# A change to a kernel

A Trainium2 kernel in raw Bass. Each change is traced through the code before it is run; then its result is given, and at the end why.

## The inputs

From the reference program:

~~~python
D_MODEL = 1024
BATCH = 1
SEQ = 256
DEPTH = 1
DEC_BATCH = 1
DEC_SEQ = 1024
PAST_LEN = 128
GRID_W = 64
NA_HEADS = 8
NA_HEAD_DIM = 64
NA_WIDTH = NA_HEADS * NA_HEAD_DIM
NA_KH_MAX = 8
NA_KW = 16
HG_HEADS = 4
HG_HEAD_DIM = 128
HG_WIDTH = HG_HEADS * HG_HEAD_DIM
HG_CHUNK = 64
N_EXPERTS = 16
EC_FACTOR = 2
D_FF = 2 * D_MODEL
IN_WIDTH = 3 * NA_WIDTH + 5 * HG_WIDTH + 2 * D_MODEL
ALPHA = (2 * DEPTH) ** 0.25
BETA = (8 * DEPTH) ** -0.25
LN_EPS = 1e-5
RMS_EPS = 1e-6
NEG_BIG = -1e30
F_MIN = 1e-30
kernel_name = 'hybrid_na_hgrn2_ec_encoder'
_drawn_inputs = setup_inputs
def setup_inputs(seed: int = 0) -> dict:
    key = jax.random.key(seed)
    ks = jax.random.split(key, 21)
    nrm = lambda k, shape, s: jax.random.normal(k, shape, jnp.float32) * s
    return {
        'x_prompt': nrm(ks[0], (BATCH, SEQ, D_MODEL), 1.0),
        'x_sample': nrm(ks[1], (DEC_BATCH, DEC_SEQ, D_MODEL), 1.0),
        'ln_in_g': 1.0 + nrm(ks[2], (D_MODEL,), 0.02),
        'ln_in_b': nrm(ks[3], (D_MODEL,), 0.02),
        'w_in': nrm(ks[4], (DEPTH, D_MODEL, IN_WIDTH), D_MODEL ** -0.5),
        'na_rpb': nrm(ks[5], (DEPTH, NA_HEADS, 2 * NA_KH_MAX - 1, 2 * NA_KW - 1), 0.1),
        'hg_lb_fwd': nrm(ks[6], (DEPTH, HG_WIDTH), 0.1),
        'hg_lb_bwd': nrm(ks[7], (DEPTH, HG_WIDTH), 0.1),
        'hg_norm_g': 1.0 + nrm(ks[8], (DEPTH, HG_WIDTH), 0.02),
        'w_branch_na': nrm(ks[9], (DEPTH, NA_WIDTH, D_MODEL), NA_WIDTH ** -0.5),
        'w_branch_hg': nrm(ks[10], (DEPTH, HG_WIDTH, D_MODEL), HG_WIDTH ** -0.5),
        'w_out': nrm(ks[11], (DEPTH, D_MODEL, D_MODEL), BETA * D_MODEL ** -0.5),
        'ln1_g': 1.0 + nrm(ks[12], (DEPTH, D_MODEL), 0.02),
        'ln1_b': nrm(ks[13], (DEPTH, D_MODEL), 0.02),
        'w_router': nrm(ks[14], (DEPTH, D_MODEL, N_EXPERTS), D_MODEL ** -0.5),
        'w_gate_e': nrm(ks[15], (DEPTH, N_EXPERTS, D_MODEL, D_FF), D_MODEL ** -0.5),
        'w_up_e': nrm(ks[16], (DEPTH, N_EXPERTS, D_MODEL, D_FF), D_MODEL ** -0.5),
        'w_down_e': nrm(ks[17], (DEPTH, N_EXPERTS, D_FF, D_MODEL), BETA * D_FF ** -0.5),
        'ln2_g': 1.0 + nrm(ks[18], (DEPTH, D_MODEL), 0.02),
        'ln2_b': nrm(ks[19], (DEPTH, D_MODEL), 0.02),
    }
def setup_inputs(seed=0):
    import zlib
    import numpy as np
    out = dict(_drawn_inputs(seed))
    spreads = {}
    factors = {'ln_in_b': 2.685,
     'na_rpb': 8.0,
     'hg_norm_g': 8.0,
     'ln1_g': 2.685,
     'ln2_g': 8.401,
     'ln2_b': 8.245,
     'ln1_b': 3.423}
    for name, (base, spread) in spreads.items():
        noise = np.random.default_rng([zlib.crc32(name.encode()), seed]).standard_normal(out[name].shape)
        drawn = base * np.exp(spread * noise) if base else spread * noise
        out[name] = __import__('jax').numpy.asarray(drawn.astype(out[name].dtype))
    for name, factor in factors.items():
        out[name] = (out[name] * factor).astype(out[name].dtype)
    return out
~~~

## The kernel

This version passes the check below. Parts that the changes do not touch are left out, as marked.

~~~python
import math
from contextlib import ExitStack
import concourse.bass as bass
from concourse import mybir
F32 = mybir.dt.float32
F32R = mybir.dt.float32r
I32 = mybir.dt.int32
U32 = mybir.dt.uint32
U8 = mybir.dt.uint8
ACT = mybir.ActivationFunctionType
ALU = mybir.AluOpType
AX = mybir.AxisListType
P = 128
D = 1024
KD = D // P
SEQS = ((0, 256), (256, 1024))
T = 1280
NT = T // P
GRID_W = 64
NA_HEADS, NA_DIM = 8, 64
KH, KW = 8, 16
HG_HEADS = 4
NAW = NA_HEADS * NA_DIM
HGW = HG_HEADS * P
IN_W = 3 * NAW + 5 * HGW + 2 * D
COL_Q, COL_K, COL_V = 0, NAW, 2 * NAW
COL_HQ, COL_ZF, COL_ZB, COL_I, COL_G = (3 * NAW + n * HGW for n in range(5))
COL_GATE = 3 * NAW + 5 * HGW
NE = 16
CAPS = (2 * 256 // NE, 2 * 1024 // NE)
TOK = CAPS[0] + CAPS[1]
FF = 2 * D
# ... lines 33 to 35 left out
NEG_BIG = -1e30
F_MIN = 1e-30
SLAB = 512
NSLAB = IN_W // SLAB
class Steps:
    def __init__(self, per):
        self.per, self.base, self.n = per, 0, 0
    def round(self, r):
        assert self.n in (0, self.per), (self.n, self.per)
        self.base, self.n = r * self.per, 0
    def next(self):
        self.n += 1
        return self.base + self.n
class Stage:
# ... lines 50 to 53 left out
    def sb(self, name, shape, dt=F32):
        return self.ctx.enter_context(self.nc.sbuf_tensor(f"{self.name}_{name}", shape, dt))
    def ps(self, name, shape, dt=F32):
        return self.ctx.enter_context(self.nc.psum_tensor(f"{self.name}_{name}", shape, dt))
    def sem(self, name):
        self.semaphores.append(self.nc.alloc_semaphore(f"{self.name}_{name}"))
        return self.semaphores[-1]
    def sems(self, name, n):
        return [self.sem(f"{name}{i}") for i in range(n)]
# ... lines 63 to 68 left out
def in_steps(eng, parts):
    last = max(lag for lag, _ in parts)
# ... lines 71 to 74 left out
    first = (last + 1) // 2
    for n in range(2 * first):
        step(n // 2, n % 2)
    with eng.Fori(first, NT // 2) as i:
# ... lines 79 to 82 left out
def rows_of(vector_ap, n):
    return bass.AP(vector_ap.tensor, offset=vector_ap.offset, ap=[[0, P], [1, n]])
def stage_consts(nc, ident):
    with ExitStack() as ctx:
        s = Stage(nc, ctx, "const")
        zeroed, made = s.sem("zeroed"), s.sem("made")
        with nc.Block() as block:
            @block.gpsimd
            def _(pool):
                nc.gpsimd.memset(ident[:], 0.0).then_inc(zeroed, 1)
                pool.wait_ge(zeroed, 1)
# ... lines 94 to 99 stand in the diff
LATER = (8, 9, 10, 11)
TOKENS = ((0, 512), (512, 512), (1024, 256))
def stage_front(nc, ident, x, g, b, xln, w_in, h, hT, qk, xs, ws, xT_hi, xT_lo, room, carry,
                stored, bias_on_pool, load_pair):
    NB, XB = len(stored), 3
    units = []
    for j, slab in enumerate(ORDER):
        if slab in TURNED + HALVED:
            units += [(j, n, (c, a, count)) for n, (c, (a, count)) in
                      enumerate((c, part) for c in range(SLAB // P) for part in TOKENS)]
        else:
            units += [(j, t, None) for t in range(NT)]
    N = len(units)
    first = [next(i for i, unit in enumerate(units) if unit[0] == j) for j in range(len(ORDER))] + [N]
    split = [ORDER[j] in HALVED for j, _, _ in units]
    slot = [sum(1 + half for half in split[:i]) for i in range(N + 1)]
    pair_at = first[-2] + 2
    assert set(HALVED) < set(ORDER[:-1]) and len(ORDER) % 2 == 0
    high = {slot[i] for i in range(N) if split[i]}
    LATE = len(LATER) * KD
    assert ORDER[0] not in TURNED + HALVED and NT + 2 * LATE + 2 <= N and 2 * NT + 3 * (2 * NT - 1) < N
    with ExitStack() as ctx:
# ... lines 122 to 134 left out
        g_ready, b_ready, half_made = (s.sem(n) for n in ("g_ready", "b_ready", "half_made"))
        measured, var_ready, var_eps, rstd_ready, centred, y_ready, y_turned, x_hi, x_lo = (s.sem(n) for n in (
            "measured", "var_ready", "var_eps", "rstd_ready", "centred", "y_ready", "y_turned", "x_hi", "x_lo"))
        x_ready, y_stored, xs_stored = s.sems("x_ready", XB), s.sems("y_stored", 2), s.sem("xs_stored")
        w_ready, w_hi_done, w_lo_done = s.sems("w_ready", 2), s.sem("w_hi_done"), s.sem("w_lo_done")
        late_ready, late_hi, late_lo, late_stored = (s.sem(n) for n in (
            "late_ready", "late_hi", "late_lo", "late_stored"))
        mm_done, copied = s.sem("mm_done"), s.sems("copied", NB)
# ... lines 143 to 147 left out
        def width(i):
# ... lines 149 to 156 left out
        with nc.Block() as block:
            @block.sync
            def _(sp):
# ... lines 160 to 171 left out
                def store_xs(n):
# ... lines 173 to 175 left out
                    sp.dma_start(xs[t, :, v], (xT_hi, xT_lo)[v][:, :, rows(t)].bitcast(F32)).then_inc(xs_stored, 16)
                def load_late(n):
                    if n >= 1:
                        sp.wait_ge(late_lo, n)
                    at = LATER[n // KD] * SLAB
# ... lines 181 to 184 left out
                def store(i):
                    j, t, turned = units[i]
                    for m in range(slot[i], slot[i + 1]):
# ... lines 188 to 193 left out
                        elif turned:
                            c, a, count = turned
                            at = (ORDER[j] - TURNED[0]) * SLAB + c * P
# ... lines 197 to 301 left out
            def _(act):
# ... lines 303 to 323 left out
                def evict(i):
# ... lines 325 to 331 left out
                    src = acc[i % NB][:, 0:width(i)]
# ... lines 333 to 356 left out
            def _(dve):
# ... lines 358 to 379 left out
                def centre(t):
                    dve.wait_ge(var_ready, t + 1)
                    nc.vector.scalar_tensor_tensor(x_in[t % XB], x_in[t % XB], mv[:, t % 2, 0:1], g_all, ALU.subtract,
                                                   ALU.mult).then_inc(centred, 1)
                def shift(t):
# ... lines 385 to 389 left out
                    nc.vector.scalar_tensor_tensor(y[t % 2], x_in[t % XB], rstd[:, t % 2:t % 2 + 1], b_all, ALU.mult,
                                                   ALU.add).then_inc(y_ready, 1)
# ... lines 392 to 398 left out
                def evict(i):
# ... lines 400 to 407 left out
                    src = acc[i % NB][:, 0:width(i)]
# ... lines 409 to 412 left out
                    else:
                        nc.vector.tensor_copy(out[:, n, 0:width(i)], src).then_inc(copied[n], 1)
# ... lines 415 to 438 left out
                for i in range(NT, N):
                    j, t, _ = units[i]
                    if 4 <= t < 6 and j + 1 < len(ORDER):
                        weight_lo(j + 1, t - 4)
                    if i % 2 or split[i]:
                        evict(i)
# ... lines 445 to 503 stand in the diff
    return on_pool
def load_heads_of(sp, qk, hp, q, k_hi, k_lo, done):
    for u in range(2):
        head = slice((2 * hp + u) * NA_DIM, (2 * hp + u + 1) * NA_DIM)
        for half in range(2):
            part = slice(half * NA_DIM, (half + 1) * NA_DIM)
            sp.dma_start(q[part, u, :].bitcast(F32), qk[0, half, head, :]).then_inc(done, 16)
# ... lines 511 to 546 stand in the diff
                def load_qk(hp):
# ... lines 548 to 555 stand in the diff
                load_v(0)
                load_qk(1)
                load_v(1)
                for hp in range(2, NA_HEADS // 2):
                    sp.wait_ge(pv_done, (hp - 1) * PAIRS)
                    load_qk(hp)
                    load_v(hp)
                    store(hp - 2)
                load_filler(sp)
                sp.wait_ge(qk_done, (NA_HEADS // 2 - 1) * N)
                load_first_head(sp)
                for hp in range(NA_HEADS // 2 - 2, NA_HEADS // 2):
                    store(hp)
# ... lines 569 to 632 stand in the diff
                        if j < G // 2:
                            scores(2 * j + u)
                        if 2 <= j < G // 2 + 2:
                            turn(2 * (j - 2) + u)
                    if j >= 3:
                        values(j - 3)
# ... lines 639 to 676 stand in the diff
                    if j >= 4:
                        copy_o(j - 4)
                    if 1 <= j < G // 2 + 1:
                        invert(j - 1)
                        norm(2 * j - 2)
                    if j < G // 2:
                        bias(2 * j + 1)
                    if 1 <= j < G // 2 + 1:
                        norm(2 * j - 1)
# ... lines 686 to 702 stand in the diff
                        copy_p(g - 4)
                    if g < G:
                        exp(g)
# ... lines 706 to 710 left out
def stage_recurrence(nc, ident, h, hT, xs, ws, lb, lb_in, o, room, carry, filling, o_stored,
                     head_in, aT_stored, load_first_weights):
    assert all(first % P == 0 and tokens % P == 0 for first, tokens in SEQS)
    starts = {first // P for first, _ in SEQS}
    ends = {(first + tokens) // P - 1 for first, tokens in SEQS}
# ... lines 716 to 718 left out
    WS = 3
    NR = 3
    MASKS = 1 + 2 * LEVELS
    SETUP, PER = 5 + 2 + 3 + MASKS, 3 * 2
    U = len(LATER) * NT
    HERE = U - TAIL
    fw, fx, fw_in, fx_in, fx_half, f_copied, f_stored = filling
# ... lines 726 to 732 stand in the diff
        W = s.sb("W", [P, WS, 2, T])
        qi = room[:, 0:2 * T].rearrange("p (d t) -> p d t", d=2)
        kiT = room[:, 2 * T:4 * T].rearrange("p (d c t) -> p d c t", d=2, c=NT)
        S = s.sb("S", [P, 2, NT, P])
        A = room[:, 4 * T:5 * T]
        mask = s.sb("mask", [P, LEVELS, 4 * P], U8)
        cols_i, rows_i, xor_i = (W[:, 0, 0, n * 512:(n + 1) * 512].bitcast(I32) if n < 2 else
                                 W[:, 0, 1, 0:512].bitcast(I32) for n in range(3))
        below = W[:, 0, 1, 512:1024]
# ... lines 742 to 744 left out
        fout = [room[:, 5 * T:5 * T + SLAB], s.sb("fout", [P, SLAB])[:]]
        ring = [s.ps(f"ring{m}", [P, 512]) for m in range(NR)]
        l_ps = [s.ps(f"l{m}", [P, 512]) for m in range(NG)]
        f_acc = [s.ps(f"facc{m}", [P, SLAB]) for m in range(2)]
        k_in, q_in, v_in = ([first, s.sem(name)] for first, name in zip(head_in, ("k_in1", "q_in1", "v_in1")))
        (iota_done, q_done, z_done, clamped, ln_done, scanned, dec_done, pool_d, dve_d,
         exp_done, w_ready, qi_done, ki_turned, ki_copied, l_mm, a_done, ds_mm, s_made, o_mm, o_copied,
         chain, lb_ready) = (s.sem(n) for n in (
# ... lines 753 to 755 left out
        z_opened, a_opened, k_scaled = s.sem("z_opened"), s.sem("a_opened"), s.sem("k_scaled")
# ... lines 757 to 799 left out
        with nc.Block() as block:
            @block.sync
            def _(sp):
# ... lines 803 to 824 left out
                def store_unit(i):
                    sp.wait_ge(f_copied, i + 1)
                    at = LATER[i // NT] * SLAB
# ... lines 828 to 878 left out
            def _(pe):
                done = [0]
                def fill(point):
# ... lines 882 to 899 left out
                def head(hd, w):
# ... lines 901 to 913 left out
                    def pairs(n):
                        for g, (a, count) in enumerate(CHUNK_GROUPS):
# ... lines 916 to 919 left out
                            for c in range(count):
                                cols = slice((a + c) * P, (a + c + 1) * P)
# ... lines 922 to 959 left out
                    for g, (a, count) in enumerate(CHUNK_GROUPS):
                        for c in range(a, a + count):
                            to = ring[g % NR][:, (c - a) * P:(c - a + 1) * P]
                            cols = slice(c * P, (c + 1) * P)
# ... lines 964 to 1211 left out
SAMPLE_ROWS, PROMPT_ROW = 32 + NE, 64
AFF_ROWS, AFF_COLS = PROMPT_ROW + NE, SEQS[1][1] // 2
def aff_place(t):
    at = t * P - SEQS[1][0]
# ... lines 1216 to 1218 left out
MIX_ORDER = [*range(SEQS[0][1] // P, NT), *range(SEQS[0][1] // P)]
# ... lines 1220 to 1223 left out
    assert r not in JOINT_ROUNDS or row.shape[0] == AFF_ROWS
    lanes, cols = slice(0, row.shape[0]), slice(first_col + 8 * r, first_col + 8 * r + 8)
# ... lines 1226 to 1241 left out
        s.sb("head", [P, 16])
# ... lines 1243 to 1246 left out
        nmax, total, inv = (s.sb(n, [P, 1]) for n in ("nmax", "total", "inv"))
# ... lines 1248 to 1263 left out
        lg, at = small[:, 0:NE], small[0:AFF_ROWS, P:2 * P]
# ... lines 1265 to 1866 left out
        half, r = divmod(n, SESSION)
        kind, part = divmod(r, KPARTS)
        src, row, col = (w_gate, w_up)[kind], e * D + part * PER * P, half * D
    else:
        src, row, col = w_down, e * FF + (n - INS) * PER * P, 0
    sp.dma_start(ring[g % RAW][:].rearrange("p (k n) -> p k n", n=D),
                 src[row:row + PER * P, col:col + D].rearrange("(k p) n -> p k n", p=P)).then_inc(w_ready[g % RAW], 16)
def stage_experts(nc, ident, x1, w_gate, w_up, w_down, affT, best, at, gates, picks, gates4, picks4, y, raw, low, between,
# ... lines 1875 to 1877 left out
    (_, n_prompt), (first_sample, n_sample) = SEQS
    assert AFF_COLS == n_sample // 2 and n_prompt <= AFF_COLS and EARLY_PICKS <= 3 * JOINT_ROUNDS[0]
    joint_cols = slice(CP + 8 * JOINT_ROUNDS[0], CP + 8 * JOINT_ROUNDS[0] + CP)
    prompt = slice(PROMPT_ROW, AFF_ROWS)
    PICKS = 3 * CS // 8 - 1
    with ExitStack() as ctx:
        s = Stage(nc, ctx, "moe")
        high, hdn, xT, rows_s, rows_p, xT_p = between
# ... lines 1886 to 1894 left out
        total, minus_mean, square_sum, var, rstd = (s.sb(n, [P, NORM_BUFS]) for n in (
            "total", "minus_mean", "square_sum", "var", "rstd"))
# ... lines 1897 to 1901 left out
        taken, first = s.sb("taken", [P, 2, NE]), s.sb("first", [P, NE], U8)
# ... lines 1903 to 1945 left out
        with nc.Block() as block:
# ... lines 1947 to 2266 left out
            def _(act):
# ... lines 2268 to 2311 left out
                def total_of(j):
                    u, lanes, x = norm_rows(j)
# ... lines 2314 to 2318 left out
                def squares_of(j):
                    u, lanes, x = norm_rows(j)
# ... lines 2321 to 2364 left out
            def _(dve):
                def split(g, parts=range(PER)):
                    dve.wait_ge(prompt_mm, g // SESSION + 1)
                    for k in parts:
                        dve.wait_ge(hi_done, 2 * g + k + 1)
                        cols = slice(k * D, (k + 1) * D)
# ... lines 2371 to 2390 left out
                def centre_tile(j):
                    u, lanes, x = norm_rows(j)
# ... lines 2393 to 2397 left out
                def scale_tile(j):
                    u, lanes, x = norm_rows(j)
# ... lines 2400 to 2403 left out
                def add_rows(half, n, count):
# ... lines 2405 to 2407 left out
                    rows, cols, lanes = (rows_p, rows_s)[n], slice(half * COLS, (half + 1) * COLS), slice(0, CAPS[n])
# ... lines 2409 to 2416 left out
                def gather_stats(n):
                    lanes = slice(0, CAPS[n])
                    dve.wait_ge(row_measured, 2 * n + 2)
                    nc.vector.bn_aggr(row_mv[lanes, n], row_stats[lanes, n]).then_inc(row_mv_ready, 1)
                def centre_rows(n):
                    rows, lanes = (rows_p, rows_s)[n], slice(0, CAPS[n])
# ... lines 2423 to 2425 left out
                def scale_rows(n):
                    rows, lanes = (rows_p, rows_s)[n], slice(0, CAPS[n])
# ... lines 2428 to 2455 left out
                def list_sample():
# ... lines 2457 to 2468 left out
                    nc.vector.tensor_tensor(first[:], tp_s[:, 0, 0:NE], taken[:, 0, :], ALU.is_ge).then_inc(made, 1)
                    dve.wait_ge(made, 6)
                    for x in (1, 0):
                        nc.vector.copy_predicated(taken[:, x, :], first[:], tp_s[:, x, 0:NE]).then_inc(made, 1)
# ... lines 2473 to 2479 left out
                for n in range(EARLY_PICKS, PICKS):
# ... lines 2481 to 2484 left out
                    pick(nc, n, affT[0:rows, :], best, at, CP).then_inc(chosen, 1)
# ... lines 2486 to 2536 left out
def build(nc, x, ln_in_g, ln_in_b, w_in, rpb, lb_fwd, lb_bwd, norm_g, w_na, w_hg, w_out, ln1_g, ln1_b, w_router,
          w_gate, w_up, w_down, ln2_g, ln2_b, out):
    def scratch(name, shape):
        return nc.dram_tensor(name, shape, F32).ap()
    xln, h, aT, o = scratch("xln", [T, D]), scratch("h", [T, IN_W]), scratch("aT", [NAW, T]), scratch("o", [T, HGW])
# ... lines 2542 to 2548 stand in the diff
        stage_consts(nc, ident)
        ctx.enter_context(nc.sbuf_tensor("side_pad", [P, 24], F32, side="right"))
# ... lines 2551 to 2557 stand in the diff
            pairs = bias.enter_context(ExitStack())
            carry = pairs.enter_context(nc.sbuf_tensor("carry", [P, 2 * KD * SLAB], F32R, side="right"))
            pair, pair_in = carry[:, 0:6 * T].rearrange("p (n u t) -> p n u t", n=3, u=2), b.sem("pair_in")
            pair = [pair[:, n] for n in range(3)]
            with ExitStack() as front:
# ... lines 2563 to 2572 stand in the diff
                            for name, count in (("fw_in", KRING), ("fx_in", 2)))
            fx_half, f_copied, o_stored = (nc.alloc_semaphore(f"fill_{name}") for name in ("half", "copied", "o_stored"))
            f_stored = [nc.alloc_semaphore(f"fill_stored{n}") for n in range(2)]
            filling = (fw, fx, fw_in, fx_in, fx_half, f_copied, f_stored)
            def load_filler(sp):
                for i in range(2):
                    sp.dma_start(fx[:, i].bitcast(F32), xs[i]).then_inc(fx_in[i], 16)
                for n in range(KRING):
                    sp.dma_start(fw[:, n].bitcast(F32), ws[n // KD, n % KD]).then_inc(fw_in[n], 16)
            lb, lb_in = b.sb("lb", [P, 8, HG_HEADS])[:, 0:2], b.sem("lb_in")
            head_in, aT_stored = b.sems("head_in", 3), b.sems("aT_stored", 2)
            def load_first_head(sp):
                with nc.allow_non_contiguous_dma(reason="512 lower bounds, one per partition and head"):
                    for d, src in enumerate((lb_fwd, lb_bwd)):
                        sp.dma_start(lb[:, d, :], src.rearrange("(h p) -> p h", p=P)).then_inc(lb_in, 16)
                k, q, v = (wroom[:, n * T:m * T] for n, m in ((0, 2), (2, 3), (3, 4)))
                for d in range(2):
                    sp.dma_start(k[:, d * T:(d + 1) * T], hT[(d + 1) * HGW:(d + 1) * HGW + P, :]).then_inc(head_in[0], 16)
                sp.dma_start(q, hT[0:P, :]).then_inc(head_in[1], 16)
                sp.dma_start(v.rearrange("p (c t) -> p c t", c=NT), h[:, COL_I:COL_I + P].rearrange("(t p) c -> p t c", p=P))\
                  .then_inc(head_in[2], 16)
            stage_attention(nc, ident, h, qk, table, aT, pair, pair_in, h_stored, h_stores, aT_stored, load_filler, load_first_head)
            pairs.close()
            best, at = (routing.enter_context(nc.sbuf_tensor(f"route_{n}", [AFF_ROWS, TOK], dt, side="right"))
                        for n, dt in (("best", F32), ("at", U32)))
            mix.enter_context(nc.sbuf_tensor("wroom_held", [P, SLOTS * D], F32, side="right"))
            w_in_room = [nc.alloc_semaphore(f"mo_w_ready{n}") for n in range(SLOTS)]
            def load_first_weights(sp):
                for n in range(SLOTS):
# ... lines 2602 to 2608 stand in the diff
        gates4, picks4 = s.sb("gates4", [P, NE]), s.sb("picks4", [P, NE], U32)
        affT = s.sb("affT", [AFF_ROWS, AFF_COLS])
        with ExitStack() as experts:
            m = Stage(nc, experts, "pieces")
            w_ready = m.sems("w_ready", RAW)
            with ExitStack() as shared:
                def piece(n):
                    return shared.enter_context(nc.sbuf_tensor(f"pieces_raw{n}", [P, PER * D], F32))
                shared.enter_context(nc.sbuf_tensor("pieces_head", [P, 16], F32))
                ring = [piece(n) for n in range(OVER_MIX)]
                shared.enter_context(nc.sbuf_tensor("pieces_gap", [P, GAP], F32))
# ... lines 2620 to 2623 left out
            stage_mix_out(nc, ident, h, aT, o, norm_g, w_na, w_hg, w_out, xln, ln1_g, ln1_b, w_router, x1, y, affT, best, at,
                          wroom[:].rearrange("p (n d) -> p n d", d=D), w_in_room, xs, filling, o_stored, load_first_pieces)
            mix.close()
            m.sb("low_head", [P, 16])
            low = [m.sb(f"low{n}", [P, PER * D], F32R) for n in range(OVER_MIX)]
            between = [m.sb("high", [P, HI, PER * D], F32R), m.sb("hdn", [P, NFT, 2 * CAPS[1]], F32R),
                       m.sb("xT", [P, KD, 2 * CAPS[1]], F32R), m.sb("rows_s", [CAPS[1], D]), m.sb("rows_p", [CAPS[0], D]),
                       m.sb("xT_p", [P, KD, CAPS[0]])]
# ... lines 2632 to 2636 left out
def kernel(**inputs):
# ... lines 2638 to 2652 left out
    args = [nc.dram_tensor(name, a.shape, _mybir.dt.from_np(a.dtype), kind="ExternalInput").ap()
            for name, a in arrays.items()]
    args.append(nc.dram_tensor("out", [T, D], _mybir.dt.float32, kind="ExternalOutput").ap())
# ... lines 2656 to 2658 left out
~~~

## The check

Each version is built for the chip and then run in the instruction-level simulator with its race detector on. The run must end, and the outputs must be finite and agree with the reference within bounds. A version can fail by a data race, a semaphore race, a deadlock, NaN or inf, wrong values, a read of memory that it has not written, or a refusal by the build. The simulator fills memory that was never written with NaN and refuses most reads of bytes that still belong to an earlier tile.

## Change 1, to the kernel above

~~~diff
--- before.py
+++ after.py
@@ -94,6 +94,15 @@
                 nc.gpsimd.affine_select(out=ident[:], in_=ident[:], compare_op=ALU.not_equal, fill=1.0,
                                         base=0, pattern=[[-1, P]], channel_multiplier=1).then_inc(made, 1)
                 pool.wait_ge(made, 1)
+FIRST_BLOCK = SEQS[0][1] // P
+GRID_H = SEQS[1][1] // GRID_W
+BLOCK_W = P // GRID_H
+NBLOCK = GRID_W // BLOCK_W
+NEAR = 5
+NPROMPT = 6
+assert GRID_H * BLOCK_W == P and KW == 2 * BLOCK_W and SEQS[1][0] == FIRST_BLOCK * P
+def column_blocks(view):
+    return view[:, SEQS[1][0]:T].rearrange("p (r b c) -> p b r c", r=GRID_H, c=BLOCK_W)
 ORDER = (2, 6, 7, 3, 4, 0, 1, 5)
 TURNED = (3, 4, 5)
 HALVED = (0, 1)
@@ -445,59 +454,82 @@
                     if late_at(i, 1) is not None:
                         late_low(late_at(i, 1))
     return [16 * len(range(n, slot[N], NB)) for n in range(NB)]
-NROW = 14
 KRING = 11
 SLOTS = 5
-def attention_items():
-    items = []
-    for first, tokens in SEQS:
-        rows = tokens // GRID_W
-        kh = min(KH, rows)
-        for r0 in range(0, rows, 2):
-            s0, s1 = (min(max(r - kh // 2, 0), rows - kh) for r in (r0, r0 + 1))
-            assert s0 % 2 == 0 and s1 - s0 in (0, 1)
-            items.append(((first + r0 * GRID_W) // P, (first + s0 * GRID_W) // P,
-                          (kh + s1 - s0) * GRID_W, s0 - r0 + 6, s1 != s0))
-    return items
-def bias_tables(nc, rpb, padded, sb, table, sems):
-    zeroed, read, written, loaded, masked = sems
+SAMPLE_BIAS = NA_HEADS * GRID_H * NEAR * BLOCK_W
+TABLE = SAMPLE_BIAS + NA_HEADS * NPROMPT * GRID_W
+def attention_tiles():
+    tiles = [(FIRST_BLOCK + b, slice(max(b - 1, 0), min(b + 2, NBLOCK)),
+              slice(2, 5, 2) if b == 0 else slice(0, 3, 2) if b == NBLOCK - 1 else slice(1, 4)) for b in range(NBLOCK)]
+    return [(t, None, 2 - 2 * t) for t in range(FIRST_BLOCK)] + tiles
+def bias_views(table):
+    return (table[:, 0:SAMPLE_BIAS].rearrange("p (x h r c) -> p x h r c", x=NEAR, h=NA_HEADS, r=GRID_H),
+            table[:, SAMPLE_BIAS:TABLE].rearrange("p (h n c) -> p h n c", h=NA_HEADS, c=GRID_W))
+def bias_tables(nc, rpb, padded, near, sb, steps, table, sems):
+    zeroed, read, written, loaded, masked, stepped, near_written, near_loaded = sems
     W = 2 * GRID_W - 1
     per = 2 * KH - 1
     n_rows = NA_HEADS * per
+    used = NPROMPT + 1
+    first = KH // 2
+    sample, prompt = bias_views(table)
+    at = GRID_W - KW
     def on_pool(pool, wait_turn):
         def spread(head):
-            wait_turn(head)
-            pool.dma_start(padded.ap()[head * per:(head + 1) * per],
-                           sb[head * per:(head + 1) * per, :].unsqueeze(1).to_broadcast([per, GRID_W, W]))\
+            pool.dma_start(padded.ap()[head * used:(head + 1) * used],
+                           sb[head * per + first:head * per + first + used, :].unsqueeze(1).to_broadcast([used, GRID_W, W]))\
                 .then_inc(written, 16)
         def load(head):
             pool.wait_ge(written, 16 * head + 16)
             for half in range(2):
-                row = head * per + 1 - half
+                row = head * used + 1 - half
                 src = bass.AP(padded, offset=row * GRID_W * W + GRID_W - 1,
-                              ap=[[W - 1, GRID_W], [GRID_W * W, NROW], [1, GRID_W]])
-                pool.dma_start(table[half * GRID_W:(half + 1) * GRID_W, head], src).then_inc(loaded, 16)
+                              ap=[[W - 1, GRID_W], [GRID_W * W, NPROMPT], [1, GRID_W]])
+                pool.dma_start(prompt[half * GRID_W:(half + 1) * GRID_W, head], src).then_inc(loaded, 16)
+        def spread_near(c):
+            pool.dma_start(near.ap()[c].rearrange("x n c -> n x c"), steps[0:n_rows, :, BLOCK_W - 1 - c:2 * BLOCK_W - 1 - c])\
+                .then_inc(near_written, 16)
+        def load_near(r):
+            top = min(max(r - KH // 2, 0), GRID_H - KH)
+            src = bass.AP(near, offset=(top - r + KH - 1) * BLOCK_W,
+                          ap=[[NEAR * n_rows * BLOCK_W, BLOCK_W], [per * BLOCK_W, NEAR * NA_HEADS], [1, KH * BLOCK_W]])
+            to = sample[r * BLOCK_W:(r + 1) * BLOCK_W, :, :, top:top + KH].rearrange("p x h r c -> p (x h) (r c)")
+            pool.dma_start(to, src).then_inc(near_loaded, 16)
         nc.gpsimd.memset(sb[0:n_rows, :], 0.0).then_inc(zeroed, 1)
-        pool.wait_ge(zeroed, 1)
-        pool.dma_start(sb[0:n_rows, GRID_W - KW:GRID_W + KW - 1], rpb.rearrange("h r c -> (h r) c")).then_inc(read, 16)
+        nc.gpsimd.memset(steps[0:n_rows], -NEG_BIG).then_inc(zeroed, 1)
+        nc.gpsimd.memset(table[:, 0:SAMPLE_BIAS], -NEG_BIG).then_inc(zeroed, 1)
+        pool.wait_ge(zeroed, 3)
+        pool.dma_start(sb[0:n_rows, at:at + 2 * KW - 1], rpb.rearrange("h r c -> (h r) c")).then_inc(read, 16)
         pool.wait_ge(read, 16)
         nc.gpsimd.tensor_scalar(sb[0:n_rows, :], sb[0:n_rows, :], -1.0, None, ALU.mult).then_inc(zeroed, 1)
-        pool.wait_ge(zeroed, 2)
+        pool.wait_ge(zeroed, 4)
+        wide = 2 * BLOCK_W - 1
+        for x, (low, high) in enumerate(((0, wide), (BLOCK_W - 1, wide), (0, wide), (0, BLOCK_W - 1), (0, wide))):
+            begin = at + (0, 0, BLOCK_W, 2 * BLOCK_W, 2 * BLOCK_W)[x]
+            nc.gpsimd.tensor_copy(steps[0:n_rows, x, low:high], sb[0:n_rows, begin + low:begin + high]).then_inc(stepped, 1)
+        pool.wait_ge(stepped, NEAR)
+        for c in range(BLOCK_W):
+            spread_near(c)
         for head in range(NA_HEADS):
+            wait_turn(head)
             spread(head)
+            if head == 0:
+                pool.wait_ge(near_written, 16 * BLOCK_W)
+            for r in range(2 * head, 2 * head + 2):
+                load_near(r)
             load(head)
+        pool.wait_ge(near_loaded, 16 * GRID_H)
         pool.wait_ge(loaded, 16 * 2 * NA_HEADS)
-        w = GRID_W - KW
         n = 0
         for half in range(2):
-            rows = table[half * GRID_W:(half + 1) * GRID_W].rearrange("p h n c -> p (h n) c")
-            nc.gpsimd.affine_select(out=rows[:, :, 0:w], in_=rows[:, :, 0:w], compare_op=ALU.is_ge, fill=-NEG_BIG,
-                                    base=KW // 2, pattern=[[0, NA_HEADS * NROW], [1, w]],
+            rows = prompt[half * GRID_W:(half + 1) * GRID_W].rearrange("p h n c -> p (h n) c")
+            nc.gpsimd.affine_select(out=rows[:, :, 0:at], in_=rows[:, :, 0:at], compare_op=ALU.is_ge, fill=-NEG_BIG,
+                                    base=KW // 2, pattern=[[0, NA_HEADS * NPROMPT], [1, at]],
                                     channel_multiplier=-1).then_inc(masked, 1)
             n += 1
             pool.wait_ge(masked, n)
             nc.gpsimd.affine_select(out=rows[:, :, KW:], in_=rows[:, :, KW:], compare_op=ALU.is_gt, fill=-NEG_BIG,
-                                    base=KW // 2 - KW, pattern=[[0, NA_HEADS * NROW], [-1, w]],
+                                    base=KW // 2 - KW, pattern=[[0, NA_HEADS * NPROMPT], [-1, at]],
                                     channel_multiplier=1).then_inc(masked, 1)
             n += 1
             pool.wait_ge(masked, n)
@@ -511,36 +543,44 @@
             sp.dma_start(k_hi[part, u, :].bitcast(F32), qk[1, 0, head, :]).then_inc(done, 16)
             sp.dma_start(k_lo[part, u, :].bitcast(F32), qk[1, 1, head, :]).then_inc(done, 16)
 def stage_attention(nc, ident, h, qk, table, aT, pair, pair_in, h_stored, h_stores, stored, load_filler, load_first_head):
-    items = [(hp, u, n % 2) + item for hp in range(NA_HEADS // 2) for n, (item, u) in
-             enumerate((item, u) for item in attention_items() for u in range(2))]
-    N = 2 * len(attention_items())
+    tiles = attention_tiles()
+    PAIRS = len(tiles)
+    N = 2 * PAIRS
+    items = [(hp, u) + tile for hp in range(NA_HEADS // 2) for tile in tiles for u in range(2)]
     G = len(items)
-    MAXK = (KH + 1) * GRID_W
+    MAXK = 3 * P
     SLOTS, PSLOTS = 6, 4
+    SBANKS, TBANKS = 4, 3
     BANK = 512
-    PAIRS = N // 2
+    sample_bias, prompt_bias = bias_views(table)
     assert NA_DIM * 2 == P
-    assert all(row == 2 and keys == MAXK for *_, keys, row, two in items if two)
-    two_first = next(n for n in range(N) if items[n][-1])
     with ExitStack() as ctx:
         s = Stage(nc, ctx, "na")
         q, k_hi, k_lo = ([pair[n], s.sb(name, [P, 2, T], F32R)] for n, name in enumerate(("q", "k_hi", "k_lo")))
+        q_blocks = s.sb("q_blocks", [P, 2, 2, NBLOCK * P], F32R)
         v = s.sb("v", [P, 2, NT, P])
-        inner = s.sb("inner", [P, 4, KH + 1, GRID_W])
-        sc = s.sb("sc", [P, SLOTS, 5 * P])
-        pT = s.sb("pT", [P, PSLOTS, 5 * P])
+        sc = s.sb("sc", [P, SLOTS, MAXK])
+        pT = s.sb("pT", [P, PSLOTS, MAXK])
+        nmax, total, inv = (s.sb(name, [P, SLOTS]) for name in ("nmax", "total", "inv"))
         out = s.sb("out", [P, 2, T])
-        nmax, total, inv = (s.sb(name, [P, SLOTS]) for name in ("nmax", "total", "inv"))
-        s_ps = [s.ps(f"s{m}", [P, 2, 512]) for m in range(2)]
-        t_ps = s.ps("t", [P, 3 * BANK])
+        s_ps = [s.ps(f"s{m}", [P, BANK]) for m in range(SBANKS)]
+        t_ps = [s.ps(f"t{m}", [P, BANK]) for m in range(TBANKS)]
         o_ps = s.ps("o", [P, BANK])
         loaded, v_in = s.sems("loaded", 2), s.sems("v_in", 2)
         qk_done, biased, exp_done, inverted, normed = (s.sem(n) for n in ("qk_done", "biased", "exp", "inverted", "normed"))
         p_turned, p_copied, pv_done, o_copied = (s.sem(n) for n in ("p_turned", "p_copied", "pv_done", "o_copied"))
-        inner_copied, inner_edges, padded = s.sem("inner_copied"), s.sem("inner_edges"), s.sem("padded")
-        def turned_at(g):
-            n = -(-items[g][5] // P)
-            return 0 if g % 2 == 0 else 3 * BANK - n * P
+        q_grouped = s.sem("q_grouped")
+        def queries_of(hp, u, t):
+            return q[hp % 2][:, u, t * P:(t + 1) * P] if t < FIRST_BLOCK else \
+                q_blocks[:, hp % 2, u, (t - FIRST_BLOCK) * P:(t - FIRST_BLOCK + 1) * P]
+        def keys_of(view, near):
+            return view[:, 0:FIRST_BLOCK * P] if near is None else column_blocks(view)[:, near]
+        def key_tiles(near):
+            return list(range(FIRST_BLOCK)) if near is None else list(range(FIRST_BLOCK + near.start, FIRST_BLOCK + near.stop))
+        def count_of(g):
+            return len(key_tiles(items[g][3])) * P
+        def as_keys(flat, near):
+            return flat if near is None else flat.rearrange("p (b n) -> p b n", n=P)
         with nc.Block() as block:
             @block.sync
             def _(sp):
@@ -548,8 +588,12 @@
                     w = hp % 2
                     load_heads_of(sp, qk, hp, q[w], k_hi[w], k_lo[w], loaded[w])
                 def load_v(hp):
-                    sp.dma_start(v[:, hp % 2], h[:, COL_V + hp * P:COL_V + (hp + 1) * P]
-                                 .rearrange("(t p) c -> p t c", p=P)).then_inc(v_in[hp % 2], 16)
+                    cols = slice(COL_V + hp * P, COL_V + (hp + 1) * P)
+                    sp.dma_start(v[:, hp % 2, 0:FIRST_BLOCK], h[0:FIRST_BLOCK * P, cols].rearrange("(t p) c -> p t c", p=P))\
+                      .then_inc(v_in[hp % 2], 16)
+                    grid = h[FIRST_BLOCK * P:T, cols].rearrange("(r b c) n -> b r c n", r=GRID_H, c=BLOCK_W)
+                    for b in range(NBLOCK):
+                        sp.dma_start(v[:, hp % 2, FIRST_BLOCK + b], grid[b]).then_inc(v_in[hp % 2], 16)
                 def store(hp):
                     sp.wait_ge(o_copied, (hp + 1) * PAIRS)
                     sp.dma_start(aT[hp * P:(hp + 1) * P, :], out[:, hp % 2]).then_inc(stored[hp % 2], 16)
@@ -569,64 +613,55 @@
             @block.gpsimd
             def _(pool):
                 for hp in range(NA_HEADS // 2):
-                    heads, to = slice(2 * hp, 2 * hp + 2), slice(hp % 2 * 2, hp % 2 * 2 + 2)
+                    w = hp % 2
+                    if hp == 0:
+                        pool.wait_ge(pair_in, 16 * 12)
+                    else:
+                        pool.wait_ge(loaded[w], 16 * 12 * ((hp + 1) // 2))
                     if hp >= 2:
-                        pool.wait_ge(biased, (hp - 1) * N)
-                    nc.gpsimd.tensor_copy(inner[:, to], table[:, heads, 2:2 + KH + 1, :]).then_inc(inner_copied, 1)
-                    pool.wait_ge(inner_copied, hp + 1)
-                    nc.gpsimd.memset(inner[0:64, to, KH, :], -NEG_BIG).then_inc(inner_edges, 1)
-                    pool.wait_ge(inner_edges, 2 * hp + 1)
-                    nc.gpsimd.memset(inner[64:128, to, 0, :], -NEG_BIG).then_inc(inner_edges, 1)
-                    pool.wait_ge(inner_edges, 2 * hp + 2)
+                        pool.wait_ge(qk_done, (hp - 1) * N)
+                    for u in range(2):
+                        nc.gpsimd.tensor_copy(q_blocks[:, w, u].rearrange("p (b r c) -> p b r c", r=GRID_H, c=BLOCK_W),
+                                              column_blocks(q[w][:, u])).then_inc(q_grouped, 1)
             @block.tensor
             def _(pe):
                 def scores(g):
-                    hp, u, _, t, k0, keys, row, two = items[g]
+                    hp, u, t, near, _ = items[g]
                     w = hp % 2
                     if g == 0:
                         pe.wait_ge(pair_in, 16 * 12)
                     if g % N == 0 and hp >= 1:
                         pe.wait_ge(loaded[w], 16 * 12 * ((hp + 1) // 2))
-                    if g >= 2:
-                        pe.wait_ge(biased, g - 1)
-                    parts = -(-keys // BANK)
-                    width = keys // parts
-                    for a in range(parts):
-                        cols = slice(k0 * P + a * width, k0 * P + (a + 1) * width)
-                        to = s_ps[g % 2][:, a, 0:width]
-                        nc.tensor.matmul(to, q[w][:, u, t * P:(t + 1) * P], k_hi[w][:, u, cols], start=True, stop=False)
-                        last = nc.tensor.matmul(to, q[w][:, u, t * P:(t + 1) * P], k_lo[w][:, u, cols], start=False,
-                                                stop=True)
-                    last.then_inc(qk_done, 1)
+                    if g >= SBANKS:
+                        pe.wait_ge(biased, g - SBANKS + 1)
+                    if t == FIRST_BLOCK:
+                        pe.wait_ge(q_grouped, 2 * hp + u + 1)
+                    to = s_ps[g % SBANKS][:, 0:count_of(g)]
+                    q_t = queries_of(hp, u, t)
+                    nc.tensor.matmul(to, q_t, keys_of(k_hi[w][:, u], near), start=True, stop=False)
+                    nc.tensor.matmul(to, q_t, keys_of(k_lo[w][:, u], near), start=False, stop=True).then_inc(qk_done, 1)
                 def turn(g):
-                    n = -(-items[g][5] // P)
                     pe.wait_ge(normed, g + 1)
-                    if g == 0:
-                        pe.wait_ge(padded, 1)
-                    if g >= 2:
-                        pe.wait_ge(p_copied, g - 1)
-                    first = turned_at(g)
-                    order = sorted(range(n), key=lambda c: (first + c * P) // BANK == 1)
-                    for c in order:
-                        if (first + c * P) // BANK == 1 and g >= 1:
-                            pe.wait_ge(p_copied, g)
-                        last = nc.tensor.transpose(t_ps[:, first + c * P:first + (c + 1) * P],
-                                                   sc[:, g % SLOTS, c * P:(c + 1) * P], ident[:])
+                    if g >= TBANKS:
+                        pe.wait_ge(p_copied, g - TBANKS + 1)
+                    for c in range(0, count_of(g), P):
+                        last = nc.tensor.transpose(t_ps[g % TBANKS][:, c:c + P], sc[:, g % SLOTS, c:c + P], ident[:])
                     last.then_inc(p_turned, 1)
                 def values(i):
-                    hp, _, _, t, k0, keys, row, two = items[2 * i]
+                    hp, _, _, near, _ = items[2 * i]
                     w = hp % 2
                     pe.wait_ge(p_copied, 2 * i + 2)
                     if i % PAIRS == 0:
-                        pe.wait_ge(v_in[w], 16 * (hp // 2 + 1))
+                        pe.wait_ge(v_in[w], 16 * (NBLOCK + 1) * (hp // 2 + 1))
                     if i >= 1:
                         pe.wait_ge(o_copied, i)
-                    for c in range(0, keys, P):
+                    at = key_tiles(near)
+                    for n, kt in enumerate(at):
                         for u in range(2):
                             lanes = slice(u * NA_DIM, (u + 1) * NA_DIM)
-                            last = nc.tensor.matmul(o_ps[lanes, 0:P], v[:, w, k0 + c // P, lanes],
-                                                    pT[:, (2 * i + u) % PSLOTS, c:c + P],
-                                                    start=(c == 0), stop=(c + P >= keys))
+                            last = nc.tensor.matmul(o_ps[lanes, 0:P], v[:, w, kt, lanes],
+                                                    pT[:, (2 * i + u) % PSLOTS, n * P:(n + 1) * P],
+                                                    start=(n == 0), stop=(n == len(at) - 1))
                     last.then_inc(pv_done, 1)
                 for j in range(G // 2 + 3):
                     for u in range(2):
@@ -639,38 +674,42 @@
             @block.vector
             def _(dve):
                 def bias(g):
-                    hp, u, _, t, k0, keys, row, two = items[g]
-                    parts, n = -(-keys // BANK), g % SLOTS
-                    width = keys // parts
+                    hp, u, t, near, at = items[g]
+                    n, count = g % SLOTS, count_of(g)
                     dve.wait_ge(qk_done, g + 1)
-                    if two and g % N == two_first:
-                        dve.wait_ge(inner_edges, 2 * hp + 2)
                     if g >= SLOTS:
                         dve.wait_ge(p_turned, g - SLOTS + 1)
-                    rows = inner[:, hp % 2 * 2 + u] if two else table[:, 2 * hp + u, row:row + keys // GRID_W, :]
+                    head = 2 * hp + u
+                    if near is None:
+                        table_of = prompt_bias[:, head, at:at + count // GRID_W, :].rearrange("p n c -> p (n c)")
+                    else:
+                        table_of = sample_bias[:, at, head].rearrange("p x r c -> p x (r c)")
                     nc.vector.tensor_tensor_reduce(
-                        sc[:, n, 0:keys].rearrange("p (a c) -> p a c", a=parts), s_ps[g % 2][:, 0:parts, 0:width],
-                        rows.rearrange("p n c -> p (n c)").rearrange("p (a c) -> p a c", a=parts), 1.0, -NEG_BIG,
-                        ALU.add, ALU.min, nmax[:, n:n + 1]).then_inc(biased, 1)
+                        as_keys(sc[:, n, 0:count], near), as_keys(s_ps[g % SBANKS][:, 0:count], near), table_of,
+                        1.0, -NEG_BIG, ALU.add, ALU.min, nmax[:, n:n + 1]).then_inc(biased, 1)
                 def invert(i):
                     dve.wait_ge(exp_done, 2 * i + 2)
                     both = slice(2 * i % SLOTS, 2 * i % SLOTS + 2)
                     nc.vector.reciprocal(inv[:, both], total[:, both]).then_inc(inverted, 1)
                 def norm(g):
-                    keys, n = items[g][5], g % SLOTS
+                    n, count = g % SLOTS, count_of(g)
                     dve.wait_ge(inverted, g // 2 + 1)
-                    nc.vector.tensor_scalar(sc[:, n, 0:keys], sc[:, n, 0:keys], inv[:, n:n + 1], None, ALU.mult)\
+                    nc.vector.tensor_scalar(sc[:, n, 0:count], sc[:, n, 0:count], inv[:, n:n + 1], None, ALU.mult)\
                       .then_inc(normed, 1)
                 def copy_o(i):
-                    hp, _, _, t = items[2 * i][:4]
+                    hp, _, t, near, _ = items[2 * i]
                     dve.wait_ge(pv_done, i + 1)
                     if i == 0:
                         for sem, count in zip(h_stored, h_stores):
                             dve.wait_ge(sem, count)
                     if i % PAIRS == 0 and hp >= 2:
                         dve.wait_ge(stored[hp % 2], 16 * (hp // 2))
-                    nc.vector.tensor_copy(out[:, hp % 2, t * P:(t + 1) * P], o_ps[:, 0:P]).then_inc(o_copied, 1)
-                nc.vector.memset(sc[:, :, MAXK:5 * P], 0.0).then_inc(padded, 1)
+                    src = o_ps[:, 0:P]
+                    if near is None:
+                        nc.vector.tensor_copy(out[:, hp % 2, t * P:(t + 1) * P], src).then_inc(o_copied, 1)
+                    else:
+                        nc.vector.tensor_copy(column_blocks(out[:, hp % 2])[:, t - FIRST_BLOCK],
+                                              src.rearrange("p (r c) -> p r c", c=BLOCK_W)).then_inc(o_copied, 1)
                 for j in range(G // 2 + 4):
                     if j < G // 2:
                         bias(2 * j)
@@ -686,17 +725,15 @@
             @block.scalar
             def _(act):
                 def exp(g):
-                    keys, n = items[g][5], g % SLOTS
+                    count, n = count_of(g), g % SLOTS
                     act.wait_ge(biased, g + 1)
-                    nc.scalar.activation(sc[:, n, 0:keys], sc[:, n, 0:keys], ACT.Exp, bias=nmax[:, n:n + 1], scale=-1.0,
+                    nc.scalar.activation(sc[:, n, 0:count], sc[:, n, 0:count], ACT.Exp, bias=nmax[:, n:n + 1], scale=-1.0,
                                          accum_out=total[:, n:n + 1]).then_inc(exp_done, 1)
                 def copy_p(g):
-                    keys = items[g][5]
                     act.wait_ge(p_turned, g + 1)
                     if g >= PSLOTS:
                         act.wait_ge(pv_done, (g - PSLOTS) // 2 + 1)
-                    cols, first = -(-keys // P) * P, turned_at(g)
-                    nc.scalar.activation(pT[:, g % PSLOTS, 0:cols], t_ps[:, first:first + cols], ACT.Copy)\
+                    nc.scalar.activation(pT[:, g % PSLOTS, 0:count_of(g)], t_ps[g % TBANKS][:, 0:count_of(g)], ACT.Copy)\
                       .then_inc(p_copied, 1)
                 for g in range(G + 4):
                     if g >= 4:
@@ -726,7 +763,7 @@
     with ExitStack() as ctx:
         s = Stage(nc, ctx, "hg")
         k = [carry[:, 0:2 * T].rearrange("p (d t) -> p d t", d=2), s.sb("k", [P, 2, T])[:]]
-        qT = [carry[:, 2 * T:3 * T], s.sb("qT", [P, T])[:]]
+        qT = [carry[:, 2 * T:3 * T], room[:, 5 * T + SLAB:6 * T + SLAB]]
         v = [carry[:, 3 * T:4 * T].rearrange("p (c t) -> p c t", c=NT), s.sb("v", [P, NT, P])[:]]
         f, lf = s.sb("f", [P, 2, T]), s.sb("lf", [P, 2, T])
         E, decay = s.sb("E", [P, 2, NT, P + 1]), s.sb("decay", [P, 2, NT])
@@ -2542,7 +2579,8 @@
     x1, y = scratch("x1", [T, D]), scratch("y", [T, D])
     qk = scratch("qk", [2, 2, NAW, T])
     hT, xs, ws = scratch("hT", [3 * HGW, T]), scratch("xs", [NT, P, 2, KD, P]), scratch("ws", [len(LATER), KD, P, 2, SLAB])
-    padded = nc.dram_tensor("padded", [NA_HEADS * (2 * KH - 1), GRID_W, 2 * GRID_W - 1], F32)
+    padded = nc.dram_tensor("padded", [NA_HEADS * (NPROMPT + 1), GRID_W, 2 * GRID_W - 1], F32)
+    near = nc.dram_tensor("near", [BLOCK_W, NEAR, NA_HEADS * (2 * KH - 1), BLOCK_W], F32)
     with ExitStack() as ctx:
         s = Stage(nc, ctx, "main")
         ident = s.sb("ident", [P, P])
@@ -2551,7 +2589,7 @@
         routing, mix = ctx.enter_context(ExitStack()), ctx.enter_context(ExitStack())
         with ExitStack() as bias:
             b = Stage(nc, bias, "bias")
-            table = b.sb("table", [P, NA_HEADS, NROW, GRID_W])
+            table = b.sb("table", [P, TABLE])
             with ExitStack() as under:
                 under.enter_context(nc.sbuf_tensor("under_route", [P, 2 * TOK], F32, side="right"))
                 wroom = under.enter_context(nc.sbuf_tensor("wroom", [P, SLOTS * D], F32, side="right"))
@@ -2563,10 +2601,11 @@
                 f = Stage(nc, front, "front")
                 xT_hi, xT_lo = f.sb("xT_hi", [P, KD, T], F32R), f.sb("xT_lo", [P, KD, T], F32R)
                 wide = f.sb("wide", [NA_HEADS * (2 * KH - 1), 2 * GRID_W - 1])
-                on_pool = bias_tables(nc, rpb, padded, wide, table, f.sems("table", 5))
+                steps = f.sb("steps", [NA_HEADS * (2 * KH - 1), NEAR, 2 * BLOCK_W - 1])
+                on_pool = bias_tables(nc, rpb, padded, near, wide, steps, table, f.sems("table", 8))
                 h_stored = b.sems("h_stored", 4)
                 h_stores = stage_front(nc, ident, x, ln_in_g, ln_in_b, xln, w_in, h, hT, qk, xs, ws, xT_hi, xT_lo,
-                            table[:].rearrange("p h n c -> p (h n c)"), carry[:], h_stored, on_pool,
+                            table[:], carry[:], h_stored, on_pool,
                             lambda sp: load_heads_of(sp, qk, 0, *pair, pair_in))
             fw, fx = b.sb("fw", [P, KRING, 2, SLAB], F32R), b.sb("fx", [P, 2, 2, KD, P], F32R)
             fw_in, fx_in = ([nc.alloc_semaphore(f"fill_{name}{n}") for n in range(count)]
@@ -2602,7 +2641,7 @@
                     src = (w_na, w_hg)[n * P // NAW]
                     sp.dma_start(wroom[:, n * D:(n + 1) * D], src[n * P % NAW:n * P % NAW + P, :])\
                       .then_inc(w_in_room[n], 16)
-            stage_recurrence(nc, ident, h, hT, xs, ws, lb, lb_in, o, table[:].rearrange("p h n c -> p (h n c)"),
+            stage_recurrence(nc, ident, h, hT, xs, ws, lb, lb_in, o, table[:],
                              wroom[:], filling, o_stored, head_in, aT_stored, load_first_weights)
         gates = [s.sb(f"gates{n}", [CAPS[n], NE]) for n in range(2)]
         picks = [s.sb(f"picks{n}", [CAPS[n], NE + 1], U32) for n in range(2)]
~~~

### Trace

1. Hunks in order.
 - Constants and `column_blocks`: block shapes 16 by 8.
 - `bias_tables`: new `steps`, DRAM `near`, a `table` split in two, three more semaphores, a memset over `table[:, 0:SAMPLE_BIAS]`, and `wait_turn` moved out of `spread`.
 - `stage_attention`: blocked tiles, new `q_blocks`, smaller `sc` and `pT`, PSUM as 4 `s`, 3 `t` and 1 `o`, new `q_grouped`, no `inner`.
 - `load_v`: nine DMAs per pair.
 - Pool, PE, DVE and ACT bodies are re-indexed.
 - Recurrence: `qT[1]` moves into `room`.
 - `build`: new `table` size, `near`, `steps`, eight table semaphores, `table[:]` as room.

2. Geometry. `GRID_H` = 16, `BLOCK_W` = 8, `NBLOCK` = 8. A query column 8b+c has its window from 8b+c-8 to 8b+c+7, inside blocks b-1 to b+1. Block 0 needs columns 0..15, blocks 0 and 1; block 7 needs 48..63, blocks 6 and 7. Block 6 starts at 40..47, so three blocks suffice. The slices (2,4), (0,2) and (1,2,3) have matching lengths 2, 2 and 3.

3. Are the column offsets of `steps` right? `sb` holds distance d at index d+63, and step i stands for key minus query plus 7. Previous block: d = i-15, index 48+i, and `begin` = 48. Same block: 56+i. Next block: 64+i. The masked previous variant keeps i of 7..14, which is d >= -8. The masked next variant keeps i of 0..6, which is d <= 7. `spread_near(c)` takes 7-c to 15-c, which gives key minus c plus 7. These agree with the window.

4. Rows. `load_near(0)`: top 0, offset row 7. `load_near(8)`: top 4, row 3. `load_near(15)`: top 8, row 0. The largest row is 7+7 = 14, inside `per` = 15. Merging x and h needs source stride 8*15*8 = 960 = `n_rows * BLOCK_W`, and destination stride 8*128 = 1024; both hold. Partitions r*8+c match the `(b r c)` order of `q_blocks`.

5. Prompt bias. `padded` row j of a head holds rpb row 4+j, so `load` puts rpb row 5-half+n at n. Tile 0 starts at n = 2, row 7-half; tile 1 at n = 0, row 5-half. Both are the key-row distance plus 7. The last row read is 1+5 = 6 of 7. Both affine masks keep their old conditions over 48 rows of 64 columns.

6. Counts on Pool: `zeroed` is 3 after the memsets and 4 after the negation; `stepped` is 5; `near_written` needs 128 from eight DMAs; `near_loaded` needs 256 from 16; `loaded` needs 256 from 16. Each wait equals everything issued so far, so no partial sum of overlapping DMAs can pass it. `near` is read only after the full 128, the completion wait that the Trainium skill's DMA page requires between dependent DMAs.

7. Who else owns the bytes of the new memset? `stage_front` receives `table[:]` as its `room`, alongside `on_pool`. Before the change, the first write to `table` was `load(0)`, which followed `spread(0)`, which began with `wait_turn(head)`. The earlier prelude wrote only `sb`. Now `nc.gpsimd.memset(table[:, 0:SAMPLE_BIAS], -NEG_BIG)` stands ahead of every `wait_turn`. Its range is floats 0..5119 on all 128 partitions, well into the room. The `zeroed` wait orders it only with later Pool work, never with the front's users of the room.

8. Does a printed line make the room free earlier? The lines carving `room` and the Pool block calling `on_pool` are left out. The printed LN code indexes `x_in[t % XB]`, `y[t % 2]`, `g_all` and `b_all` as views rather than whole tensors. Three, two, one and one rows of 1024 make 7168 floats, exactly the old 8*14*64. That is consistent with the room holding them but does not prove it. No printed wait precedes the memset. If Pool reaches it at the stage's start, it races with the input loads, `centre` and `shift`. The suspicion stays open, with the visible guard bypassed.

9. Slots and PSUM. `scores(4)` waits `biased` 1, `turn(3)` waits `p_copied` 1, `bias(6)` waits `p_turned` 1, `copy_p(4)` waits `pv_done` 1. Each frees exactly the reused slot. PSUM is 4+3+1 = 8 banks, each tile 384 fp32 or fewer. The two heads in `o_ps` write lanes 0..63 and 64..127, different quadrants, so their `start` flags do not disturb each other under the PSUM page's zero-region rule.

10. Deadlock. At PE trip j, `turn(2j-3)` needs norm from DVE trip j-1 and `copy_p(2j-6)`, whose `pv_done` j-4 came earlier. `values(j-3)` needs `copy_p(2j-5)`, behind `exp(2j-2)`, whose bias is in DVE trip j-1. `copy_o(j-4)` needs `values(j-4)`. Nothing circles.

11. `q_blocks`. Pool waits 192 on `pair_in` for pair 0, and 192, 192, 384 on `loaded` for pairs 1, 2 and 3. Pair 2 also waits `qk_done` 20 before overwriting slot 0. PE waits `q_grouped` 2hp+u+1 at tile 2. A reload of `q[w]` follows `pv_done`, hence those scores, hence Pool's reads; `load_first_head` follows `qk_done` 60 by the same chain. GpSimd touches only SBUF here.

12. V loads: 9*16 = 144 per pair and parity, matched by `16 * (NBLOCK + 1) * (hp // 2 + 1)`. The source [16, 8, 128] and destination [128, 128] hold equal elements in the same order; whether the builder wants equal ranks is not printed. `copy_o` scatters [P, 16, 8] back to token order.

13. Space in attention, in floats: ident 128, pad 24, table 8192, carry 8192, fw 11264, fx 4096, lb 32, three second slots 7680, `q_blocks` 4096, v 2560, sc 2304, pT 1536, small 18, out 2560. The sum is 52682, or 210728 bytes, under about 212,800 by about 2,100, for the printed buffers. In the front, table grows 4096 bytes and `steps` adds 300; its total cannot be formed.

14. Recurrence `qT[1]` takes 6912..8191, exactly up to `TABLE` = 8192, beyond `fout[0]` at 6400..6911. The last printed bias reads belong to the previous Block.

15. Weighing: arithmetic, slot reuse and counts all close. The one access lacking a printed order is the early memset into the front's room, placed ahead of the turn wait that guarded every former table write. The forecast is a data race there, met in the first stage; hidden Pool waits before `on_pool` are what could save it.

Verdict before the run: it fails with a data race (chance of passing: 45 in 100).

### Result

The version passed the check. It also gave the right result on a Trainium2 chip.

## Why change 1 passed

A near version failed with a data race:

~~~text
PsumBankConflict: PSUM bank conflict (core 0): DVE READ(na_o) and the earlier PE WRITE(na_o) both use PSUM bank 7, partitions 0-31, and nothing orders them: the earlier instruction is PE instruction #2363 and engine DVE is only synchronized with PE instructions through #2354.
Prior Instruction I-4163 :  PE Matmult out=[dt.float32@na_o_set+128:[[256, 64], [1, 128]]] in=[dt.float32@na_pT_set+896:[[1536, 128], [1, 128]], dt.float32@na_v_set+128:[[2560, 128], [1, 64]]] start_tensor_calc=False stop_tensor_calc=True tile_size=(128, 64) tile_position=(0, 0) 
[cut]
~~~

From that version to this one:

~~~diff
--- before.py
+++ after.py
@@ -566,5 +566,5 @@
         s_ps = [s.ps(f"s{m}", [P, BANK]) for m in range(SBANKS)]
         t_ps = [s.ps(f"t{m}", [P, BANK]) for m in range(TBANKS)]
-        o_ps = s.ps("o", [P, 2, P])
+        o_ps = s.ps("o", [P, BANK])
         loaded, v_in = s.sems("loaded", 2), s.sems("v_in", 2)
         qk_done, biased, exp_done, inverted, normed = (s.sem(n) for n in ("qk_done", "biased", "exp", "inverted", "normed"))
@@ -654,11 +654,11 @@
                     if i % PAIRS == 0:
                         pe.wait_ge(v_in[w], 16 * (NBLOCK + 1) * (hp // 2 + 1))
-                    if i >= 2:
-                        pe.wait_ge(o_copied, i - 1)
+                    if i >= 1:
+                        pe.wait_ge(o_copied, i)
                     at = key_tiles(near)
                     for n, kt in enumerate(at):
                         for u in range(2):
                             lanes = slice(u * NA_DIM, (u + 1) * NA_DIM)
-                            last = nc.tensor.matmul(o_ps[lanes, i % 2, :], v[:, w, kt, lanes],
+                            last = nc.tensor.matmul(o_ps[lanes, 0:P], v[:, w, kt, lanes],
                                                     pT[:, (2 * i + u) % PSLOTS, n * P:(n + 1) * P],
                                                     start=(n == 0), stop=(n == len(at) - 1))
@@ -705,5 +705,5 @@
                     if i % PAIRS == 0 and hp >= 2:
                         dve.wait_ge(stored[hp % 2], 16 * (hp // 2))
-                    src = o_ps[:, i % 2, :]
+                    src = o_ps[:, 0:P]
                     if near is None:
                         nc.vector.tensor_copy(out[:, hp % 2, t * P:(t + 1) * P], src).then_inc(o_copied, 1)
~~~

Most exposed is the single output bank `o_ps`, which PE writes in `values(i)` and DVE reads in `copy_o(i)`. Before its first matmul `values(i)` has `if i >= 1: pe.wait_ge(o_copied, i)`, so the matmuls of pair i (items 2i and 2i+1) start only after `copy_o(i-1)` has finished. `dve.wait_ge(pv_done, i + 1)` orders the opposite direction. Reader and writer alternate.

The near version split the bank into halves, `s.ps("o", [P, 2, P])`, and relaxed the wait to `o_copied, i - 1` from i = 2. Its halves are disjoint in bytes, yet both lie in bank 7. The message shows a PE write at `na_o_set+128`, the odd half, from `na_pT_set+896` (slot 2, second key tile) and `na_v_set+128` (slot 0, key tile 1). That is likely the last key tile of `values(1)` for `u` = 0. The DVE read is likely `copy_o(0)`, whose only wait on the output matmuls was for `pv_done` 1. The message does not print that read.

The deciding rule is in the Trainium skill's PSUM page and in the message: ordering is owed per bank and 32-partition quadrant, whatever the columns. By that page the near version's overlap would raise `PSUM_COLLISION` on a chip (not run). The passing version did run on a chip and was right.

The `s` and `t` rings differ because each slot has its own bank.

The trace in hindsight. Steps 7, 8 and 15 turned a missing order into the forecast. They assumed that `wait_turn(head)` guards the room. Printed code did not establish that: the call stood at the top of the old `spread(head)`, which writes only DRAM, and after `wait_turn(0)` alone the new `load_near(0)` writes on its 8 partitions half of the sample region's floats, scattered from 0 to 5055. A per-head release of the room does not fit that; pacing, or one release for all heads, does. Step 8 called its 7168-float match consistent, not proof, yet the verdict leaned on the front using those bytes. The clean run shows that no unordered access was found; which line orders the memset, or whether the front uses those floats at all, is not printed.

Step 9 counted `o_ps` as one bank and checked its quadrants, but never set `pe.wait_ge(o_copied, i)` against `dve.wait_ge(pv_done, i + 1)`. Step 10 also omitted that edge: `values(j-3)` needs `copy_o(j-4)`, in DVE trip j, which needs `values(j-4)` from PE trip j-1 and stands behind `bias(2j)`, whose `scores(2j)` comes earlier in PE trip j, so nothing circles.

The 52682 floats of step 13 and the slot waits of step 9 recount correctly.

To carry over. When attention code is re-tiled and PSUM is shared between a PE writer and a DVE reader, pair the waits in both directions per bank and quadrant; disjoint columns of one bank do not count as double buffering.
